# A change to a kernel

A Trainium2 kernel in Tile. Each change is traced through the code before it is run; then its result is given, and at the end why.

## The reference

~~~python
import numpy as np
def setup_inputs():
    batch, seq, dim = 16, 512, 1024
    num_heads = 16
    return {
        "x": np.random.randn(batch, seq, dim).astype(np.float32),
        "cos": np.random.randn(seq, dim // num_heads // 2).astype(np.float32),
        "sin": np.random.randn(seq, dim // num_heads // 2).astype(np.float32),
        "num_heads": num_heads,
    }
def reference(x: np.ndarray, cos: np.ndarray, sin: np.ndarray, num_heads: int) -> np.ndarray:
    batch, seq, dim = x.shape
    head_dim = dim // num_heads
    half_dim = head_dim // 2
    x = x.reshape(batch, seq, num_heads, head_dim)
    x1, x2 = x[..., :half_dim], x[..., half_dim:]
    cos = cos[None, :, None, :]
    sin = sin[None, :, None, :]
    rotated = np.concatenate([
        x1 * cos - x2 * sin,
        x1 * sin + x2 * cos
    ], axis=-1)
    return rotated.astype(np.float32)
import numpy as _np_drawn
_drawn = setup_inputs
def setup_inputs():
    _np_drawn.random.seed(119921227)
    return _drawn()
~~~

## The kernel

This version passes the check below.

~~~python
import dataclasses
from contextlib import ExitStack
import concourse.bass as bass
import concourse.tile as tile
from concourse import bass_utils, masks, mybir
from concourse._compat import with_exitstack
@with_exitstack
def kernel_body(
    ctx: ExitStack,
    tc: tile.TileContext,
    x: bass.AP,
    cos: bass.AP,
    sin: bass.AP,
    num_heads: int,
    out: bass.AP,
):
    nc = tc.nc
    P = nc.NUM_PARTITIONS
    batch, seq, dim = x.shape
    nh = num_heads
    hd = dim // nh
    half = hd // 2
    bf16 = mybir.dt.bfloat16
    f32 = mybir.dt.float32
    nb = 2
    nslabs = batch // nb
    rpp = nb * seq // P
    W = rpp * dim
    TP = 16
    TS = P // TP
    TW = seq * half // TP
    out_flat = out.rearrange("b s h d -> b s (h d)")
    singles = ctx.enter_context(tc.tile_pool(name="singles", bufs=1))
    pairs = ctx.enter_context(tc.tile_pool(name="pairs", bufs=3))
    psum = ctx.enter_context(tc.tile_pool(
        name="psum", bufs=1, space=bass.MemoryType.PSUM))
    def view(t, offset, *dims):
        return dataclasses.replace(t, offset=t.offset + offset,
                                   ap=[t.ap[0], *[list(d) for d in dims]])
    places = [pairs.tile([P, 2 * W], f32, tag="pair", name="pair") for _ in range(3)]
    def here(s, n=1):
        return view(places[s // 2 % 3], s % 2 * W, (1, n * W))
    def there(t, s, n=1):
        return bass.AP(tensor=t.tensor, offset=t.offset + s // 2 * 2 * P * W + s % 2 * W,
                       ap=[[2 * W, P], [1, n * W]])
    def issue(out, in_):
        tc.keep_in_program_order(nc.sync.dma_start(out=out, in_=in_))
    def load(s, n=1, parts=slice(None)):
        issue(here(s, n)[parts], there(x, s, n)[parts])
    def store(s, n=1, parts=slice(None)):
        issue(there(out_flat, s, n)[parts], here(s, n)[parts])
    EVEN, ODD = slice(0, P, 2), slice(1, P, 2)
    load(0)
    cos_sb = singles.tile([P, TW], f32, tag="cos_sb")
    sin_sb = singles.tile([P, TW], f32, tag="sin_sb")
    for t, src in ((cos_sb, cos), (sin_sb, sin)):
        nc.vector.memset(t, 0.0)
        issue(t[::TS], bass.AP(
            tensor=src.tensor, offset=src.offset, ap=[[TW, TP], [1, TW]]))
    load(1)
    for s in (2, 4):
        for parts in (EVEN, ODD):
            load(s, 2, parts)
    pick = singles.tile([P, 4 * P], bf16, tag="pick")
    nc.gpsimd.memset(pick, 0.0)
    for e in range(2):
        for g in range(2):
            part = view(pick, (2 * e + g) * P + e, (2 * TP, P // (2 * TP)), (2, TP))
            nc.gpsimd.affine_select(
                out=part, in_=part, compare_op=mybir.AluOpType.not_equal,
                fill=1.0 - 2.0 * g, base=0, pattern=[[0, P // (2 * TP)], [-TS, TP]],
                channel_multiplier=1)
    tab1 = singles.tile([P, 2 * TW], bf16, tag="tab1")
    for i, t in enumerate((cos_sb, sin_sb)):
        nc.vector.tensor_copy(out=view(tab1, i * TW, (1, TW)), in_=t)
    accs, tabs = [], []
    for h in range(2):
        acc = psum.tile([P, 2 * rpp * hd], f32, tag=f"acc{h}", name="acc")
        for i in range(2):
            for f in range(2):
                for e in range(2):
                    nc.tensor.matmul(
                        view(acc, i * rpp * hd + f * half, (hd, rpp), (1, half)),
                        view(pick, (2 * e + i * f) * P, (1, P)),
                        view(tab1, i * TW + (2 * e + h) * rpp * half, (half, rpp), (1, half)),
                        start=e == 0, stop=e == 1)
        accs.append(acc)
        tabs.append(singles.tile([P, 2 * rpp * hd], bf16, tag=f"tab{h}", name="tab"))
    nc.vector.tensor_copy(out=tabs[0], in_=accs[0])
    passes = []
    for s in range(nslabs):
        r = 0
        for n in {0: (4, 4), nslabs - 1: (4, 2, 2)}.get(s, (rpp,)):
            passes.append((s, r, n))
            r += n
    def halves(u):
        s, r, n = u
        t = here(s).bitcast(bf16)
        return [view(t, (2 * r + i * n) * dim, (1, n * dim)) for i in range(2)]
    def cast(u):
        s, r, n = u
        copy(halves(u)[0], view(here(s), r * dim, (1, n * dim)))
    def copy(out, in_):
        tc.keep_in_program_order(nc.scalar.copy(out=out, in_=in_))
    for i, u in enumerate(passes):
        s, r, n = u
        if i == 0:
            cast(u)
            cast(passes[1])
            copy(tabs[1], accs[1])
            cast(passes[2])
        elif s > 0:
            for v in passes:
                if v[0] == s + 1:
                    cast(v)
        lo, up = halves(u)
        for t, a in ((up, 0), (lo, rpp * hd)):
            nc.vector.tensor_mul(
                out=t, in0=lo,
                in1=view(tabs[s % 2], a + r * hd, (hd, n), (0, nh), (1, hd)))
        nc.vector.tensor_add(
            out=up, in0=up, in1=view(lo, half, (hd, n * nh), (-half, 2), (1, half)))
        copy(view(here(s), r * dim, (1, n * dim)), up)
        if s == 1:
            for act in (store, load):
                for parts in (EVEN, ODD):
                    act(0 if act is store else 6, 2, parts)
        elif s % 2 and r + n == rpp:
            for parts in (EVEN, ODD) if s == 5 else (slice(None),):
                store(s - 1, 2, parts)
_INS = ['x', 'cos', 'sin', 'num_heads']
_OUTS = [((16, 512, 16, 64), 'float32')]
_NUMBERS = {'num_heads': 16}
def kernel(**inputs):
    import numpy as _np
    import concourse.bacc as _bacc
    import concourse.tile as _tile
    from concourse import mybir as _mybir
    from concourse.bass_utils import run_bass_kernel_spmd as _run
    nc = _bacc.Bacc("TRN2", target_bir_lowering=False, num_devices=1)
    arrays, args = {}, []
    for name in _INS:
        if name in _NUMBERS:
            args.append(_NUMBERS[name])
            continue
        a = _np.ascontiguousarray(inputs[name])
        if a.dtype.kind in "iu":
            a = a.astype(_np.int64)
        arrays[f"in_{name}_dram"] = a
        args.append(nc.dram_tensor(f"in_{name}_dram", a.shape, _mybir.dt.from_np(a.dtype), kind="ExternalInput").ap())
    for i, (shape, dtype) in enumerate(_OUTS):
        dt = _mybir.dt.from_np(_np.dtype(dtype))
        args.append(nc.dram_tensor(f"out_{i}_dram", shape, dt, kind="ExternalOutput").ap())
    with _tile.TileContext(nc) as tc:
        kernel_body(tc, *args)
    r = _run(nc, [arrays], core_ids=[0])
    got = tuple(r.results[0][f"out_{i}_dram"] for i in range(len(_OUTS)))
    return got[0]
~~~

## The check

Each version is built for the chip and then run in the instruction-level simulator with its race detector on. The run must end, and the outputs must be finite and agree with the reference within bounds. A version can fail by a data race, a semaphore race, a deadlock, NaN or inf, wrong values, a read of memory that it has not written, or a refusal by the build. The simulator fills memory that was never written with NaN and refuses most reads of bytes that still belong to an earlier tile. Tile gives a tile its slot at its first write; tiles of one tag take their slots in the order in which the code first writes them, while other ready work may be reordered; a deadlock over slots is found when the kernel is built. The race detector takes semaphore waits and drains, with what follows from them, as order. Queue order serves between TensorE's matmuls and transposes, except in the row-tile case below; on another engine it does not order a compute instruction's write after an earlier compute instruction's read, whatever the distance. It also counts as data races, when nothing orders them, two engines on one PSUM bank and 32-partition quadrant, reads included; two matmuls from different row tiles of one tiling mode into one bank and quadrant; and two Pool instructions in which different Q7 cores both read or both write the same 16 partitions, the cores being counted from each operand's start partition. A wait on an engine's compute instruction covers its earlier compute instructions. Most reads of SBUF or PSUM bytes last written under another tensor's name are refused, padding included.

## Change 1, to the kernel above

~~~diff
--- before.py
+++ after.py
@@ -54,13 +54,18 @@
     cos_sb = singles.tile([P, TW], f32, tag="cos_sb")
     sin_sb = singles.tile([P, TW], f32, tag="sin_sb")
     for t, src in ((cos_sb, cos), (sin_sb, sin)):
-        nc.vector.memset(t, 0.0)
-        issue(t[::TS], bass.AP(
-            tensor=src.tensor, offset=src.offset, ap=[[TW, TP], [1, TW]]))
+        tc.keep_in_program_order(nc.scalar.dma_start(out=t[::TS], in_=bass.AP(
+            tensor=src.tensor, offset=src.offset, ap=[[TW, TP], [1, TW]])))
     load(1)
     for s in (2, 4):
         for parts in (EVEN, ODD):
             load(s, 2, parts)
+    i32 = mybir.dt.int32
+    keep = singles.tile([P, 1], i32, tag="keep")
+    nc.gpsimd.iota(keep, pattern=[[0, 1]], base=0, channel_multiplier=1)
+    nc.vector.tensor_single_scalar(keep, keep, TS - 1, op=mybir.AluOpType.bitwise_and)
+    nc.vector.tensor_scalar(keep, keep, 0, -1, op0=mybir.AluOpType.is_equal,
+                            op1=mybir.AluOpType.mult)
     pick = singles.tile([P, 4 * P], bf16, tag="pick")
     nc.gpsimd.memset(pick, 0.0)
     for e in range(2):
@@ -72,6 +77,9 @@
                 channel_multiplier=1)
     tab1 = singles.tile([P, 2 * TW], bf16, tag="tab1")
     for i, t in enumerate((cos_sb, sin_sb)):
+        bits = t.bitcast(i32)
+        nc.vector.tensor_tensor(out=bits, in0=bits, in1=view(keep, 0, (0, TW)),
+                                op=mybir.AluOpType.bitwise_and)
         nc.vector.tensor_copy(out=view(tab1, i * TW, (1, TW)), in_=t)
     accs, tabs = [], []
     for h in range(2):
~~~

### Trace

1. The diff, hunk by hunk.
- Hunk 1a removes `nc.vector.memset(t, 0.0)` for `cos_sb` and `sin_sb`. It moves the two table DMAs into `t[::TS]` from the sync queue (`issue`) to `nc.scalar.dma_start`, still under `keep_in_program_order`. Source and destination patterns are unchanged.
- Hunk 1b adds tile `keep` [128, 1] int32 in `singles` (tag "keep"). A GpSimd `iota` writes it, and two in-place VectorE ops follow: `bitwise_and` with `TS - 1`, then `is_equal 0` and `mult -1`.
- Hunk 2 adds, before each `tensor_copy` into `tab1`, an in-place VectorE `tensor_tensor` `bitwise_and` over `t.bitcast(i32)` with `keep` broadcast at step 0. No PSUM tile, pool depth or manual semaphore is touched.

2. Constants. P = 128, hd = 64, half = 32, rpp = 2·512/128 = 8, W = 8192, TP = 16, TS = 8, TW = 512·32/16 = 1024. `cos_sb` and `sin_sb` are [128, 1024] f32, 4096 bytes per partition. The source pattern `[[TW, TP], [1, TW]]` covers 16·1024 = 16384 elements, equal to 512·32, so the whole table is loaded.

3. Which bytes does the DMA write? The destination `t[::TS]` is `t[::8]`: partitions 0, 8, 16, …, 120. That is 16 partitions, each filled over all 1024 columns. Partitions 1–7, 9–15, …, 121–127, 112 in all, are outside the destination.

4. What went with the removed memset? It was the only instruction that wrote all 128 partitions of `cos_sb` and `sin_sb`. Its removal drops the write-after-write wait of the DMA on the memset, which is harmless. It also removes the only writer of the 112 other partitions. The remaining uses of these names are the DMA, the new `tensor_tensor` and the `tensor_copy`. The first write of each tile is now the DMA, which gives the tile its slot and covers one partition in eight.

5. Is the DMA legal on its new queue? The Trainium skill, "DMA: Bandwidth & Descriptors", states that plain DMAs issued from ACT are HWDGE like those from SP, and that only casts and accumulates need GpSimd. Both sides are f32, so there is no cast. The neighbours on the ScalarE queue are the later `copy` calls. The first, `cast(passes[0])`, depends on `load(0)`, while the two table DMAs depend on nothing and precede it in program order. No cycle can form there: the DMAs wait for no later instruction. The sync queue loses two entries and, ahead of the passes, keeps load(0), load(1) and the four split loads into the three `pair` slots.

6. The mask `keep`, by hand. `iota` with `pattern=[[0, 1]], base=0, channel_multiplier=1` writes p to partition p, on all 128 partitions, so `keep` is fully written before VectorE reads it. GpSimd writes SBUF here, not PSUM.
- p = 0: 0 & 7 = 0, is_equal gives 1, times −1 gives −1 = 0xFFFFFFFF.
- p = 1: 1, then 0, then 0. The fp32 product is −0.0, which converts to integer 0 in an int32 output.
- p = 64: 0, then −1.
- p = 127: 7, then 0.
The values are far below 2^24, so the fp32 ALU is exact. The iota→VectorE and VectorE→VectorE dependencies are on one tile and get waits from Tile.

7. Does `iota` conflict with its Pool neighbours? The next Pool instructions are `memset(pick)` and four `affine_select` on `pick`. All operands start at partition 0 and span 128 partitions, so core k handles partitions 16k..16k+15 in each instruction. No 16-partition group is touched by two different cores, and `keep` and `pick` are separate tiles.

8. Operands of the new `tensor_tensor`. `out=bits, in0=bits` is [128, 1024] int32 in SBUF. `in1=view(keep, 0, (0, TW))` keeps dim 0 of `keep` and repeats one element 1024 times, staying inside the tile. Both inputs start at partition 0, the same quadrant, so the warning about SBUF inputs in different quadrants does not apply. All three operands are 4-byte and element aligned. The Trainium skill, "DVE: scalar operands, raw-bit mode, write accounting and state across instructions", gives AND as exact on the 32-bit lane in bit-vector mode. Whether the builder accepts each int32 form in steps 6 and 8 is decided in lines that are not printed.

9. Who writes the bytes that `in0=bits` reads? `bits = t.bitcast(i32)` is the whole tile, not `t[::TS]`.
- Trip i = 0 reads `cos_sb` on partitions 0..127, bytes 0..4095. Partition 0 holds the DMA's data, ordered by Tile's wait on the DMA. Partition 1 has no writer under any instruction (steps 3 and 4). The same holds for partitions 2–7 and every p with p & 7 ≠ 0.
- Trip i = 1, the last, does the same on `sin_sb`.
That `out` is the same tile does not help: the instruction reads `in0` before it writes, so 112·4096 bytes per tile are read without having been written.

10. Does the mask rescue this? Arithmetically it does: whatever bits lie on those partitions, NaN fill included, AND with 0 gives 0x00000000. On the loaded partitions AND with −1 keeps the value. The following `tensor_copy` would then see the same contents as after the old memset and DMA, and the matmuls with `pick` would multiply zeros by zeros, not by NaN. The values are therefore not the fault. The check, however, lists "a read of memory that it has not written" as a failure in itself, and the AND cleans the result without removing the read.

11. Remaining places. `tab1`, `accs`, `tabs`, the passes and the stores are unchanged and read `tab1`, which the two copies write in full (2·1024 columns, 128 partitions). SBUF grows by the [128, 1] `keep` tile only, so no space sum is needed.

12. Weighing. No deadlock, race or wrong value follows from steps 5–8 and 10. One fault holds on every schedule: the `tensor_tensor` at i = 0 reads 112 partitions of `cos_sb` that nothing has written. A build refusal of an int32 form would come earlier, but no printed line shows one. A pass remains possible if the simulator only fills such bytes with NaN and lets an integer read of them through, since the AND then clears them. The forecast is that the run stops at the masked read of `cos_sb` as a read of unwritten memory.

Verdict before the run: it reads memory that it has not written, or goes out of bounds (chance of passing: 24 in 100).

### Result

The version read memory that it had not written, or went out of bounds.

~~~text
RuntimeError: Attempt to read data for sbuf tensor cos_sb_68 (id: 9) accessed memory that's partially uninitialized
~~~

## Trying a fix

Step 9 found this fault: `cos_sb_68` is the tile `cos_sb`, read whole at i = 0, and "partially uninitialized" fits its 112 unwritten partitions. `sin_sb` has the same gap. Table DMAs that cover every partition supply the bytes without restoring the memset; `keep` then clears the copies.

~~~diff
--- before.py
+++ after.py
@@ -55,6 +55,7 @@
     sin_sb = singles.tile([P, TW], f32, tag="sin_sb")
     for t, src in ((cos_sb, cos), (sin_sb, sin)):
-        tc.keep_in_program_order(nc.scalar.dma_start(out=t[::TS], in_=bass.AP(
-            tensor=src.tensor, offset=src.offset, ap=[[TW, TP], [1, TW]])))
+        for j in range(TS):
+            tc.keep_in_program_order(nc.scalar.dma_start(out=t[j::TS], in_=bass.AP(
+                tensor=src.tensor, offset=src.offset, ap=[[TW, TP], [1, TW]])))
     load(1)
     for s in (2, 4):
~~~

For j = 0..7, `t[j::TS]` names 16 partitions each, together all 128 exactly once, in both tables. The AND keeps partitions with p & 7 = 0 and zeroes the copies. The ScalarE queue now issues 16 table DMAs before its copies; none waits for a later instruction, and no tile is added. What remains is a second fault hidden behind the first, such as a wrong integer mask; the build already accepted those forms. Chance of passing: 87 in 100.

The patched version passed the check.

The run confirms that the bytes written by the 16 table DMAs end the refusal and that the rows with p & 7 = 0 survive the AND; the patched version was not run on a chip. It cures the fault, since all 128 partitions get a writer before the read, and the memset stays out. It gives up the two-DMA load: each table is fetched eight times. The clearing by 0 is untested, because `pick` weighs those rows by zero.

## Why change 1 failed

The deciding rule comes from the check and the message: a `tensor_tensor` read that covers unwritten bytes is refused, whatever the instruction then does with them. Before the change `tensor_copy(..., in_=t)` read the whole tile too, and `nc.vector.memset(t, 0.0)` protected it.

In bit-vector mode AND is exact on raw bits, so a mask of 0 would clear any stale contents on a chip; here only the checker objects.

The trace in hindsight. Step 9 decided it, on the count of steps 3 and 4.

Step 5 is false in "only casts and accumulates need GpSimd": the skill page also assigns indirect DMAs to GpSimd. Step 11 is false in saying that `tabs`, the passes and the stores "read `tab1`": only the matmuls read it. Neither error touched the outcome.

Step 8 left the int32 forms to unprinted builder lines, and the runs show that the build accepted them. Step 12's doubt is settled: the simulator refuses the read of unwritten bytes, so the mask does not save it. The pass of the patched version bears out step 6's −1 on the partitions with p & 7 = 0. Its 0 on the others is not tested, since the copies there are finite and meet zero weights in `pick`; nor is step 10's clearing of NaN.

To carry over. When a change removes a writer of a tile, such as a memset in front of a partition-strided DMA into `t[::TS]`, list the bytes still written and compare them with the span of every read of the tile. An in-place mask over the whole tile still reads the unwritten partitions, and the check refuses it.
